# A change to a kernel

A Trainium2 kernel in Tile. Each change is traced through the code before it is run; then its result is given, and at the end why.

## The inputs

From the reference program:

~~~python
D_MODEL = 1024
BATCH = 1
SEQ = 512
DEPTH = 1
N_HEADS = 8
HEAD_DIM = 64
ATTN_WIDTH = N_HEADS * HEAD_DIM
MOBA_BLOCK = 256
MOBA_TOPK = 3
MOBA_Q_CHUNK = 64
POOL_WINDOWS = (2, 4, 8, 16)
POOL_GROUPS = len(POOL_WINDOWS)
POOL_WIDTH = D_MODEL // 2
POOL_GROUP_WIDTH = POOL_WIDTH // POOL_GROUPS
N_BRANCHES = 2
IN_WIDTH = 3 * ATTN_WIDTH + POOL_WIDTH + N_BRANCHES * D_MODEL
REL_BUCKETS = 32
REL_MAX_DIST = 128
N_EXPERT_GROUPS = 4
EXPERTS_PER_GROUP = 8
N_EXPERTS = N_EXPERT_GROUPS * EXPERTS_PER_GROUP
EXPERT_TOPK = 2
D_EXPERT = D_MODEL // 2
N_MOD = 6
EPS = 1e-6
NEG_INF = -1e30
kernel_name = "hybrid_moba_pool_hmoe_adaln_block"
_drawn_inputs = setup_inputs
def setup_inputs(seed: int = 0) -> dict:
    key = jax.random.key(seed)
    ks = jax.random.split(key, 22)
    f32 = jnp.float32
    D = D_MODEL
    PGW = POOL_GROUP_WIDTH
    def nrm(k, shape, s):
        return jax.random.normal(k, shape, f32) * s
    return {
        "x": nrm(ks[0], (BATCH, SEQ, D), 1.0),
        "c": nrm(ks[1], (BATCH, D), 1.0),
        "w_ada": nrm(ks[2], (DEPTH, D, N_MOD * D), 0.5 * D ** -0.5),
        "b_ada": nrm(ks[3], (DEPTH, N_MOD * D), 0.02),
        "norm1_g": 1.0 + nrm(ks[4], (DEPTH, D), 0.05),
        "w_in": nrm(ks[5], (DEPTH, D, IN_WIDTH), D ** -0.5),
        "b_gate": nrm(ks[6], (DEPTH, N_BRANCHES * D), 0.02),
        "rel_bias": nrm(ks[7], (REL_BUCKETS, N_HEADS), 0.5),
        "pool_w": nrm(ks[8], (DEPTH, POOL_GROUPS, PGW, PGW), PGW ** -0.5),
        "pool_scale": 1.0 + nrm(ks[9], (DEPTH, POOL_WIDTH), 0.1),
        "w_branch_attn": nrm(ks[10], (DEPTH, ATTN_WIDTH, D), ATTN_WIDTH ** -0.5),
        "w_branch_pool": nrm(ks[11], (DEPTH, POOL_WIDTH, D), POOL_WIDTH ** -0.5),
        "w_out": nrm(ks[12], (DEPTH, D, D), D ** -0.5),
        "norm2_g": 1.0 + nrm(ks[13], (DEPTH, D), 0.05),
        "w_router_group": nrm(ks[14], (DEPTH, D, N_EXPERT_GROUPS), D ** -0.5),
        "b_router_group": nrm(ks[15], (DEPTH, N_EXPERT_GROUPS), 0.01),
        "w_router_expert": nrm(ks[16], (DEPTH, D, N_EXPERTS), D ** -0.5),
        "b_router_expert": nrm(ks[17], (DEPTH, N_EXPERTS), 0.01),
        "w_expert_gate": nrm(ks[18], (DEPTH, N_EXPERTS, D, D_EXPERT), D ** -0.5),
        "w_expert_up": nrm(ks[19], (DEPTH, N_EXPERTS, D, D_EXPERT), D ** -0.5),
        "w_expert_down": nrm(ks[20], (DEPTH, N_EXPERTS, D_EXPERT, D), D_EXPERT ** -0.5),
        "norm_f_g": 1.0 + nrm(ks[21], (D,), 0.05),
    }
def setup_inputs(seed=0):
    import zlib
    import numpy as np
    out = dict(_drawn_inputs(seed))
    spreads = {}
    factors = {'b_ada': 3.203,
     'norm1_g': 4.895,
     'b_gate': 8.0,
     'rel_bias': 4.289,
     'pool_scale': 3.345,
     'norm2_g': 3.212,
     'b_router_group': 26.183,
     'b_router_expert': 8.0}
    for name, (base, spread) in spreads.items():
        noise = np.random.default_rng([zlib.crc32(name.encode()), seed]).standard_normal(out[name].shape)
        drawn = base * np.exp(spread * noise) if base else spread * noise
        out[name] = jnp.asarray(drawn.astype(out[name].dtype))
    for name, factor in factors.items():
        out[name] = (out[name] * factor).astype(out[name].dtype)
    return out
~~~

## The kernel

This version passes the check below. Parts that the changes do not touch are left out, as marked.

~~~python
import math
from contextlib import ExitStack
import numpy as np
import concourse.bass as bass
import concourse.tile as tile
from concourse import mybir
from concourse._compat import with_exitstack
F32 = mybir.dt.float32
F32R = mybir.dt.float32r
BF16 = mybir.dt.bfloat16
FP16 = mybir.dt.float16
I32 = mybir.dt.int32
U32 = mybir.dt.uint32
AF = mybir.ActivationFunctionType
ALU = mybir.AluOpType
AX = mybir.AxisListType
P = 128
S = 512
D = 1024
NT = S // P
KD = D // P
HEADS = 8
DH = 64
AW = HEADS * DH
KA = AW // P
WINDOWS = (2, 4, 8, 16)
BUCKETS = 32
MAX_DIST = 128
GROUPS = 4
PER_GROUP = 8
EXPERTS = GROUPS * PER_GROUP
DE = 512
KE = DE // P
CAP = 64
EPS = 1e-6
NEG = -1e30
PADU = 16
NR = 8 + EXPERTS
X_UP, W_UP = 1024.0, 32768.0
C_ID, C_IOTA, C_PM, C_TRI, C_RC = 0, 128, 193, 197, 325
C_W = 341
C_KEEP = 197
# ... lines 43 to 53 left out
    nf = np.maximum(n, 1).astype(np.float32)
# ... lines 55 to 70 left out
):
    nc = tc.nc
    def pool(name, side="left", **kw):
        stack = ExitStack()
        p = stack.enter_context(tc.tile_pool(name=name, side=side, reuse_waits="tile", **kw))
        return p, stack
    PS = bass.MemoryType.PSUM
    cp, cp_end = pool("cp", bufs=1)
    dp = ctx.enter_context(tc.tile_pool(name="dp", bufs=1, space=bass.MemoryType.DRAM))
    r1, r1_end = pool("r1", bufs=4)
# ... lines 81 to 83 left out
    c4, c4_end = pool("c4", bufs=5)
    ra, ra_end = pool("ra", bufs=1)
    def mid(shape, dt, name):
        return c4.tile(shape, dt, tag="c4", name=name)
    def tiny(kind, shape, dt, name):
        return tp.tile(shape, dt, tag=kind, name=name)
    x2 = x[0]
    out2 = out[0]
# ... lines 92 to 96 left out
    def psm(name):
        return ps0.tile([P, 512], F32, tag="misc", bufs=2, name=name)
    NPR = 52
    prow = ra.tile([NPR, P], F32, name="prow")
    nc.scalar.dma_start(prow[0:8, :], c[0].rearrange("(k p) -> k p", p=P))
    ct = cp.tile([P, C_KEEP], F32, name="ct")
# ... lines 103 to 109 left out
    xt = st.tile([P, NT, D], F32, name="xt")
# ... lines 111 to 113 left out
    STEPS = [(0, 1), (1, 1), (2, 1), (3, 1), (4, 2), (6, 2)]
    rings, first = [r1, r0], []
    def load0(shape, name, *parts):
        t = rings[0].tile(shape, F32, tag="r", name=name)
        rings.reverse()
        for at_, src in parts:
            nc.sync.dma_start(t[at_], src.rearrange("(k p) n -> p k n", p=P))
        return t
# ... lines 122 to 130 left out
    neghalf = cp.tile([P, 1], F32, name="neghalf")
    ones = cp.tile([P, P], BF16, name="ones")
    ident16 = cp.tile([P, P], FP16, name="ident16")
    onesf = ra.tile([P, 32], F32, name="onesf")
    cpad = ra.tile([P, KD, 32], F32, name="cpad")
    def load_cols(w, name, col, nk, n=512):
        ts = []
        for k0 in range(0, nk, 4):
            t = r1.tile([P, 4, n], F32, tag="r", name=f"{name}_{k0}")
            nc.sync.dma_start(
                t, w[k0 * P : (k0 + 4) * P, col : col + n].rearrange("(k p) n -> p k n", p=P)
            )
            ts.append(t)
        return ts
    def rstd_of(ss, name):
        ms = tiny("ms", [P, 1], F32, f"ms_{name}")
        nc.vector.tensor_scalar(ms, ss, 1.0 / D, EPS, op0=ALU.mult, op1=ALU.add)
        r = tiny("rs", [P, 1], F32, f"rs_{name}")
        nc.gpsimd.tensor_tensor(r, ms, neghalf, op=ALU.pow)
        return r
    xT = st.tile([P, KD, 512], F32, name="xT")
    sums = {}
    def x_square(i):
        sums[i] = tiny("ss", [P, 1], F32, f"ss1_{i}")
        junk = st.tile([P, D], BF16, tag="junk", name=f"junk{i}")
        nc.scalar.activation(junk, xt[:, i, :], AF.Square, accum_out=sums[i])
    def x_rstd(i):
        sums[i] = rstd_of(sums[i], f"n1_{i}")
    def x_scale(i):
        nc.vector.tensor_scalar_mul(xt[:, i, :], xt[:, i, :], sums[i])
    def x_turn(i):
        xi = xt[:, i, :]
        for h in range(2):
            tag = ("xT", "xT", "v0", "v1", "v2", "v3", "xT", "xT")[2 * i + h]
            ps = ps0.tile([P, 512], F32, tag=tag, bufs=2 if tag == "xT" else 1, name=f"xT_ps{i}_{h}")
# ... lines 166 to 172 left out
            else:
                nc.vector.tensor_copy(dst, src)
    def split(dst_h, dst_l, src, sub=nc.vector):
        nc.scalar.copy(dst_h, src)
        sub.tensor_sub(dst_l, src, dst_h.bitcast(F32))
    def mm3(ps, ah, al, bh, bl, start, stop):
        nc.tensor.matmul(ps, lhsT=ah, rhs=bh, start=start, stop=False)
        nc.tensor.matmul(ps, lhsT=ah, rhs=bl, start=False, stop=False)
        nc.tensor.matmul(ps, lhsT=al, rhs=bh, start=False, stop=stop)
    hTh = ra.tile([P, KD, 512], F32R, name="hTh")
    hTl = ra.tile([P, KD, 512], F32R, name="hTl")
    cols = ra.tile([P, 2, KD], F32, name="cols")
    ku_ps = []
    parts = {}
    def step_weights(k0, nk, wvk, ada):
        wh = mid([P, nk, 512], F32R, f"wvh{k0}")
        wl = mid([P, nk, 512], F32R, f"wvl{k0}")
        split(wh, wl, wvk[:, :, P : P + 512], nc.gpsimd if nk == 1 else nc.vector)
        kuh = st.tile([P, 2, 2, P], F32R, tag="kuh", bufs=2, name=f"kuh{k0}")
        kul = st.tile([P, 2, 2, P], F32R, tag="kul", bufs=2, name=f"kul{k0}")
        for n in range(2):
            split(kuh[:, 0:nk, n, :], kul[:, 0:nk, n, :], wvk[:, :, 640 * n : 640 * n + P], nc.gpsimd)
        parts[k0] = wh, wl, kuh, kul
    def step_sums(k0, nk, wvk, ada):
        aps, w = psm(f"ada_ps{k0}"), nk * P
        for v in range(2):
            for k in range(KD):
                g = 32 * (k % 4)
                nc.tensor.matmul(
                    aps[g : g + 32, v * w : v * w + w], lhsT=cpad[:, k, :], rhs=ada[v][:, k, :],
                    start=(k < 4), stop=(k >= KD - 4),
                )
        R = parts["R", k0] = st.tile([P, 512], F32, tag="R", bufs=2, name=f"R{k0}")
        nc.scalar.copy(R[:, 0:w], aps[:, 0:w])
        nc.vector.tensor_copy(R[:, w : 2 * w], aps[:, w : 2 * w])
    def step_cols(k0, nk, wvk, ada):
# ... lines 209 to 216 left out
        shift, scale = (cols[:, v, k0 : k0 + nk] for v in range(2))
        nc.vector.tensor_add(shift, cps[:, 0:nk], pcol[:, 36 + k0 : 36 + k0 + nk])
        nc.vector.tensor_add(scale, cps[:, nk : 2 * nk], pcol[:, 44 + k0 : 44 + k0 + nk])
        nc.vector.scalar_tensor_tensor(scale, scale, 1.0, pcol[:, 8 + k0 : 8 + k0 + nk], op0=ALU.add, op1=ALU.mult)
    def step_h(k0, nk, wvk, ada, ms=range(2)):
        for k in [k0 + m for m in ms if m < nk]:
            v = xT[:, k, :]
            nc.vector.tensor_scalar(v, v, cols[:, 1, k : k + 1], cols[:, 0, k : k + 1], op0=ALU.mult, op1=ALU.add)
            split(hTh[:, k, :], hTl[:, k, :], v)
    def step_v(k0, nk, wvk, ada, m, tiles):
        wh, wl, _, _ = parts[k0]
        k = k0 + m
        for i in tiles:
            ts_ = slice(i * P, (i + 1) * P)
            mm3(v_ps[i], hTh[:, k, ts_], hTl[:, k, ts_], wh[:, m, :], wl[:, m, :], k == 0, k == KD - 1)
    def step_ku(k0, nk, wvk, ada, m):
        _, _, kuh, kul = parts[k0]
        k = k0 + m
        for n in range(2):
            if k == 0:
                ku_ps.append(ps0.tile([P, 512], F32, tag="xT", bufs=2, name=f"ku_ps{n}"))
            mm3(ku_ps[n], kuh[:, m, n, :], kul[:, m, n, :], hTh[:, k, :], hTl[:, k, :], k == 0, k == KD - 1)
    with tc.manual_schedule(engines={getattr(mybir.EngineType, n) for n in ("PE", "Activation", "DVE", "Pool")}):
# ... lines 240 to 248 left out
        ccol = ra.tile([P, 8], F32, name="ccol")
        nc.vector.tensor_copy(ccol, pc_ps[:, 0:8])
        th = ra.tile([P, 8], F32, name="th")
        nc.scalar.activation(th, ccol, AF.Tanh, scale=0.5)
        x_rstd(1)
        nc.vector.tensor_scalar_mul(ccol, ccol, 0.5)
        cact = cp.tile([P, KD], F32, name="cact")
# ... lines 256 to 270 left out
        pcol = ra.tile([P, NPR], F32, name="pcol")
        nc.vector.tensor_copy(pcol, pc_ps[:, 0:NPR])
        x_turn(3)
        v_ps = [ps0.tile([P, 512], F32, tag=f"v{i}", name=f"v_ps{i}") for i in range(NT)]
# ... lines 275 to 293 left out
        bgh = ra.tile([P, 16], F32, name="bgh")
        nc.vector.tensor_scalar_mul(bgh, pcol[:, 16:32], 0.5)
    oneh = r0.tile([BUCKETS + 1, 640 + HEADS], F32, tag="r", name="oneh")
# ... lines 297 to 300 left out
    bias_sb = st.tile([HEADS, 640], F32, name="bias_sb")
    for c0, n in ((0, 512), (512, 128)):
# ... lines 303 to 305 left out
    bias_d = dp.tile([HEADS, 640], F32, name="bias_d")
    nc.gpsimd.dma_start(bias_d, bias_sb)
    bias_s = dp.tile([HEADS, P, 640], F32, name="bias_s")
# ... lines 309 to 314 left out
    for which, off, wb in (("p", D, w_branch_pool[0]), ("a", 0, w_branch_attn[0])):
        for cc in range(0, 8, 2):
            t = r1.tile([P, KD, 256], F32, tag="r", name=f"z{which}{cc}")
# ... lines 318 to 326 left out
    at, at_end = pool("at", side="right", bufs=1)
    yAh = ya.tile([P, 4, 512], F32R, name="yAh")
    yAl = ya.tile([P, 4, 512], F32R, name="yAl")
    vsb = at.tile([P, NT, AW], F32, name="vsb")
    qT = at.tile([P, 4, 512], F32, name="qT")
    kT = at.tile([P, 4, 512], F32, name="kT")
    yPh = at.tile([P, 4, 512], F32R, name="yPh")
    yPl = at.tile([P, 4, 512], F32R, name="yPl")
    ct1 = at.tile([P, C_W - C_KEEP], F32, name="ct1")
    pw = at.tile([P, 4, P], F32, name="pw")
    nc.sync.dma_start(ct1, consts[:, C_KEEP:])
    nc.sync.dma_start(pw, pool_w[0].rearrange("g c d -> c g d"))
    tri = cp.tile([P, P], BF16, name="tri")
# ... lines 340 to 342 left out
    def utile(name):
        return au.tile([P, PADU + S], F32, tag="u", bufs=4, name=name)
# ... lines 345 to 352 left out
    def job(name, raws, ccol, nk, rh, rl):
        place[name] = len(jobs)
        jobs.append((name, raws, ccol, nk, rh, rl))
# ... lines 356 to 365 left out
    def prep(n):
        if n >= len(jobs) or n in ready:
            return
        name, raws, ccol, nk, _, _ = jobs[n]
        if nk == KD:
            wh, wl = mid([P, nk, P], F32R, f"{name}_h"), mid([P, nk, P], F32R, f"{name}_l")
        else:
            w2 = mid([P, 2, nk, P], F32R, f"{name}_hl")
            wh, wl = w2[:, 0], w2[:, 1]
        for g in range(nk // 4):
            split(wh[:, 4 * g : 4 * g + 4, :], wl[:, 4 * g : 4 * g + 4, :], raws[g][:, :, ccol : ccol + P])
        ready[n] = wh, wl
    def proj(name):
        n = place[name]
        prep(n)
        prep(n + 1)
        wh, wl = ready[n]
        _, _, _, nk, rh, rl = jobs[n]
        ps = ps1.tile([P, 512], F32, tag="pj", bufs=3, name=f"{name}_ps")
        for k in range(nk):
            mm3(ps, wh[:, k, :], wl[:, k, :], rh[:, k, :], rl[:, k, :], k == 0, k == nk - 1)
        return ps
    def qk_proj(hp):
        nc.scalar.mul(qT[:, hp, :], proj(f"q{hp}"), -(DH ** -0.5))
        if hp < 3:
            nc.vector.tensor_copy(kT[:, hp, :], proj(f"k{hp}"))
    def attention(hp):
        bts = []
        for e in range(2):
            bt = at.tile([P, 512], F32, tag="bt", bufs=2, name=f"bt{hp}_{e}")
# ... lines 396 to 399 left out
        y_ps = ps1.tile([P, 512], F32, tag="y", name=f"y{hp}")
        for i in range(NT):
            n = (i + 1) * P
            sps = [ps1.tile([P, 512], F32, tag="sc", bufs=2, name=f"s{hp}_{i}_{e}") for e in range(2)]
            for e in range(2):
                nc.tensor.matmul(
                    sps[e][:, 0:n], lhsT=qT[64 * e : 64 * e + 64, hp, i * P : (i + 1) * P],
                    rhs=kT[64 * e : 64 * e + 64, hp, 0:n], start=True, stop=True,
                )
            pts = []
            for e in range(2):
                s = at.tile([P, 512], F32, tag="sm", bufs=3, name=f"sm{hp}_{i}_{e}")
                mn = tiny("mx", [P, 1], F32, f"mn{hp}_{i}_{e}")
                nc.vector.tensor_tensor_reduce(
                    s[:, 0:n], sps[e][:, 0:n], bts[e][:, 512 - n : 512], scale=1.0, scalar=-NEG,
                    op0=ALU.add, op1=ALU.min, accum_out=mn,
                )
                l = tiny("l", [P, 1], F32, f"l{hp}_{i}_{e}")
                nc.scalar.activation(s[:, 0:n], s[:, 0:n], AF.Exp, bias=mn, scale=-1.0, accum_out=l)
                rl = tiny("rl", [P, 1], F32, f"rl{hp}_{i}_{e}")
                nc.vector.reciprocal(rl, l)
                nc.vector.tensor_scalar_mul(s[:, 0:n], s[:, 0:n], rl)
                tps = ps1.tile([P, 512], F32, tag="tp", bufs=2, name=f"tp{hp}_{i}_{e}")
                for j in range(i + 1):
                    nc.tensor.transpose(tps[:, j * P : (j + 1) * P], s[:, j * P : (j + 1) * P], ident)
                pt = at.tile([P, 512], F32, tag="pt", bufs=2, name=f"pt{hp}_{i}_{e}")
                if e == 0:
                    nc.scalar.copy(pt[:, 0:n], tps[:, 0:n])
                else:
                    nc.vector.tensor_copy(pt[:, 0:n], tps[:, 0:n])
                pts.append(pt)
            for j in range(i + 1):
                for e in range(2):
                    nc.tensor.matmul(
                        y_ps[64 * e : 64 * e + 64, i * P : (i + 1) * P],
                        lhsT=vsb[:, j, (2 * hp + e) * DH : (2 * hp + e + 1) * DH],
                        rhs=pts[e][:, j * P : (j + 1) * P], start=(j == 0), stop=(j == i),
                    )
        split(yAh[:, hp, :], yAl[:, hp, :], y_ps)
    pooled = {}
    def pool_in(g):
        w = WINDOWS[g]
        u = u0 if g == 0 else utile(f"u{g}")
        nc.gpsimd.memset(u[:, 0:PADU], 0.0)
        if g:
            nc.scalar.copy(u[:, PADU:], proj(f"u{g}"))
        a, sh = u, 1
        while sh < w:
# ... lines 448 to 452 left out
        d = utile(f"d{g}")[:, 0:S]
        nc.vector.scalar_tensor_tensor(d, a[:, PADU:], 1.0 / w, u[:, PADU:], op0=ALU.mult, op1=ALU.subtract)
        e = tiny("de", [P, 16], F32, f"de{g}")
        nc.vector.tensor_mul(e[:, 0 : w - 1], a[:, PADU : PADU + w - 1], ct1[:, C_RC - C_KEEP : C_RC - C_KEEP + w - 1])
        nc.vector.tensor_sub(d[:, 0 : w - 1], e[:, 0 : w - 1], u[:, PADU : PADU + w - 1])
        pooled[g] = d
    def pool_out(g):
        ps = ps1.tile([P, 512], F32, tag="pj", bufs=3, name=f"pw_ps{g}")
        nc.tensor.matmul(ps, lhsT=pw[:, g, :], rhs=pooled[g], start=True, stop=True)
        sc = pcol[:, 32 + g : 33 + g]
        nc.scalar.mul(yPh[:, g, :], ps, sc)
        nc.vector.scalar_tensor_tensor(
            yPl[:, g, :], ps, sc, yPh[:, g, :].bitcast(F32), op0=ALU.mult, op1=ALU.subtract
        )
    rows_d = [dp.tile([2, D], F32, name=f"rows_d{r}") for r in range(2)]
    gacc = {}
    def ada_step(n):
        r, k, v = n // 16, n // 2 % 8, n % 2
        if n % 16 == 0:
            g = gacc[r] = ga.tile([P, 2, D], F32, tag="gacc", name=f"gacc{r}")
# ... lines 473 to 476 left out
        t = mo.tile([P, D], F32, tag="ad", bufs=2, name=f"ada2_{n}")
        c0 = (2 * r + 2 + v) * D
        nc.sync.dma_start(t, wad[k * P : (k + 1) * P, c0 : c0 + D])
        g = gacc[r][:, v, :]
        if v and k % 2:
            nc.scalar.mul(t, t, cact[:, k : k + 1])
            nc.gpsimd.tensor_add(g, g, t)
        else:
            nc.vector.scalar_tensor_tensor(g, t, cact[:, k : k + 1], g, op0=ALU.mult, op1=ALU.add)
        if n % 16 == 15:
            ps = ps1.tile([P, 512], F32, tag="y", name=f"gs_ps{r}")
            for v in range(2):
                for h in range(2):
                    j = 32 * (2 * v + h)
                    nc.tensor.matmul(
                        ps[j : j + 32, :], lhsT=onesf, rhs=gacc[r][:, v, 512 * h : 512 * h + 512], start=True, stop=True
                    )
            t = ga.tile([P, 512], F32, tag="g", bufs=3, name=f"grow{r}")
            nc.scalar.copy(t, ps)
            nc.scalar.dma_start(rows_d[r].rearrange("v (h n) -> (v h) n", h=2), t[0:P:32, :])
    def gate(which, cc):
        g = ga.tile([P, 512], F32, tag="g", bufs=3, name=f"g{which}{cc}")
        b0 = cc if which == "a" else 8 + cc
        nc.scalar.activation(g, proj(f"z{which}{cc}"), AF.Tanh, bias=bgh[:, b0 : b0 + 1], scale=0.5)
        return g
    def gated(which, cc, dst, g=None):
        g = gate(which, cc) if g is None else g
        ps = proj(f"b{which}{cc}")
        nc.vector.scalar_tensor_tensor(g if dst is None else dst, g, 1.0, ps, op0=ALU.add, op1=ALU.mult)
        return g
    def pool_gated(h):
        for q in range(4):
            gated("p", 4 * h + q, mpool[h][:, q, :], zp0 if h == q == 0 else None)
            ada_step(8 * h + 2 * q)
            ada_step(8 * h + 2 * q + 1)
# ... lines 512 to 527 left out
    au_end.close()
    mo, mo_end = pool("mo", bufs=1)
    mpool = [mo.tile([P, 4, 512], F32, name=f"mpool{h}") for h in (1, 0)][::-1]
    pool_gated(0)
    attention(3)
    pool_gated(1)
    at_end.close()
    r2, r2_end = pool("r2", side="right", bufs=3)
    r3, r3_end = pool("r3", side="right", bufs=4)
    ctx.push(r2_end)
    ctx.push(r3_end)
    ring, count = [r2, r2, r2], [0]
    def load_tile(shape, src, name):
        t = ring[count[0] % len(ring)].tile(shape, F32, tag="r", name=name)
        if isinstance(src, list):
            for e, s_ in enumerate(src):
                nc.sync.dma_start(t[:, e], s_)
            count[0] += 1
            return t
        load = nc.sync.dma_start(t, src)
        if 8 <= count[0] < 18:
            tc.keep_in_program_order(load)
        count[0] += 1
        return t
    EXPERT_W = {"g": (w_expert_gate, 4), "u": (w_expert_up, 4), "d": (w_expert_down, 2)}
    def load_part(p, nm, half, dyn=None):
        w, nk = EXPERT_W[nm]
        ts = []
        for e in range(2):
            src = w[0, 2 * p + e] if dyn is None else w[0, bass.ds(dyn * 2 + e, 1)].rearrange("a k n -> (a k) n")
            src = src[half * nk * P : (half + 1) * nk * P].rearrange("(k p) n -> p k n", p=P)
            ts.append(load_tile([P, nk, 2048 // nk], src, f"e{nm}{p}_{e}_{half}"))
        return ts
    def of_parts(get):
        return {nm: lambda k, e, nk=nk, h=[get(nm, half) for half in range(2)]: h[k // nk][e][:, k % nk] for nm, (_, nk) in EXPERT_W.items()}
    def load_last(p):
        def two(nm, k0, nk, cs, name):
            src = [EXPERT_W[nm][0][0, 2 * p + e, k0 * P : (k0 + nk) * P, cs].rearrange("(k p) n -> p k n", p=P) for e in range(2)]
            return load_tile([P, 2, nk, cs.stop - cs.start], src, name)
        first = slice(0, 512)
        ts = {nm: [two(nm, k, 2, first, f"e{nm}{p}_{k}") for k in range(0, KD if nm != "d" else KE, 2)] for nm in "gud"}
        quarters = [two("d", 0, KE, slice(c0, c0 + 256), f"ed{p}_c{c0}") for c0 in (512, 768)]
        ws = {nm: lambda k, e, t=ts[nm]: t[k // 2][:, e, k % 2] for nm in "gu"}
        ws["d"] = lambda k, e, c0: (ts["d"][k // 2][:, e, k % 2] if c0 == 0 else quarters[c0 // 256 - 2][:, e, k])
        return ws
    PARTS = [(nm, half) for nm in "gud" for half in range(2)]
    loaded = {}
    wo = {}
    def load_out(t, kk):
        wo[t, kk] = r1.tile([P, 2, D], F32, tag="r", name=f"wo{t}_{kk}")
        nc.sync.dma_start(
            wo[t, kk], w_out[0, 2 * kk * P : (2 * kk + 2) * P, :].rearrange("(k p) n -> p k n", p=P)
        )
# ... lines 581 to 586 left out
    for t in range(2):
        mixh.append(r3.tile([P, KD, 256], F32R, tag="r", name=f"mixh{t}"))
        mixl.append(r3.tile([P, KD, 256], F32R, tag="r", name=f"mixl{t}"))
    for cc in range(8):
        g = gated("a", cc, None)
        (nc.vector if cc == 7 else nc.gpsimd).tensor_add(g, g, mpool[cc // 4][:, cc % 4, :])
        for t in range(2):
            split(mixh[t][:, cc, :], mixl[t][:, cc, :], g[:, 256 * t : 256 * t + 256])
# ... lines 595 to 610 left out
    r4, r4_end = pool("r4", bufs=1)
    ctx.push(r4_end)
    c4, c4_end = pool("c4b", bufs=1)
    ctx.push(c4_end)
    ring += [r4] + [r3] * 2 + [r1] * 4 + [r5a] + [r7] * 2 + [r5] * 2 + [r4s] + [r3] * 2
    rh, rh_end = pool("rh", bufs=1)
    ctx.push(rh_end)
    acc = rh.tile([P, NT, D], F32, name="acc")
    attn = [rh.tile([P, D], F32, tag="h2", bufs=NT, name=f"attn{i}") for i in range(NT)]
    h2 = []
    g1row = rh.tile([P, D], F32, tag="grow", name="g1row")
    ou, ou_end = pool("ou", bufs=1)
    oh0 = ou.tile([P, NT, P], FP16, name="oh0")
    Wt, Wt1 = (ou.tile([P, NT, EXPERTS], F32, name=f"Wt{n}") for n in range(2))
    for i in range(NT):
        nc.sync.dma_start(acc[:, i, :], x2[i * P : (i + 1) * P, :])
    nc.sync.dma_start(g1row, rows_d[0][0:1].broadcast_to([P, D]))
    g0.append(load_tile([P, 4, DE], w_expert_gate[0, 1, 512:1024].rearrange("(k p) n -> p k n", p=P), "eg0_1_1"))
    loaded[0, "g", 0], loaded[0, "g", 1] = g0[0:2], g0[2:4]
    for half in range(2):
# ... lines 631 to 635 left out
    def psj(name):
        return pj.tile([P, 512], F32, tag="pj", name=name)
    def psa(name):
        return pa.tile([P, 512], F32, tag="pa", name=name)
    def accv(i):
        return acc[:, i, :]
    wr = ou.tile([P, KD, NR], F32, name="wr")
    nc.gpsimd.memset(wr[:, :, 4:8], 0.0)
    nc.sync.dma_start(wr[:, :, 0:4], w_router_group[0].rearrange("(k p) e -> p k e", p=P))
    nc.sync.dma_start(wr[:, :, 8:NR], w_router_expert[0].rearrange("(k p) e -> p k e", p=P))
    rbias = ou.tile([P, NR], F32, name="rbias")
    nc.gpsimd.memset(rbias[:, 4:8], NEG)
    nc.sync.dma_start(rbias[:, 0:4], b_router_group.broadcast_to([P, 4]))
    nc.sync.dma_start(rbias[:, 8:NR], b_router_expert.broadcast_to([P, EXPERTS]))
    lg = ou.tile([P, NT, NR], F32, name="lg")
    def rt(shape, dt, name):
        return ou.tile(shape, dt, name=name)
# ... lines 653 to 662 left out
    ss2 = cp.tile([P, NT, 2], F32, name="ss2")
    def out_begin(t):
        alloc = psa if t == 0 else psj
        return [[alloc(f"o_ps{t}_{i}_{h}") for h in range(2)] for i in range(2)]
    def out_split(t, k):
        p = (c4, r5a, r5, r5, r4s)[(8 * t + k) % 5]
        if p is c4:
            wh, wl = c4.tile([P, D], F32R, tag="X", name=f"woh{t}_{k}"), c4.tile([P, D], F32R, tag="Y", name=f"wol{t}_{k}")
        else:
            w2 = p.tile([P, 2, D], F32R, tag="r", name=f"wohl{t}_{k}")
            wh, wl = w2[:, 0], w2[:, 1]
        split(wh, wl, wo[t, k // 2][:, k % 2, :])
        return wh, wl
    def out_tile(t, k, pss, i, wh, wl):
        a, b = mixh[t][:, k, i * P : (i + 1) * P], mixl[t][:, k, i * P : (i + 1) * P]
        for h in range(2):
            cs = slice(512 * h, 512 * h + 512)
            mm3(pss[i][h], a, b, wh[:, cs], wl[:, cs], k == 0, k == KD - 1)
    halves, AHEAD = {}, 3
    def out_ahead(n):
        if n < 2 * KD and n not in halves:
            halves[n] = out_split(n // KD, n % KD)
    def out_step(t, k, pss, tiles=(0, 1)):
        for n in range(AHEAD + 1):
            out_ahead(8 * t + k + n)
        for i in tiles:
            out_tile(t, k, pss, i, *halves[8 * t + k])
    posm = cp.tile([P, NT, EXPERTS], F32, name="posm")
    def residual(i, pss):
        for h in range(2):
            cs = slice(512 * h, 512 * h + 512)
            nc.vector.tensor_mul(attn[i][:, cs], pss[h], g1row[:, cs])
        for h in range(2):
            cs = slice(512 * h, 512 * h + 512)
            (nc.gpsimd if i < 3 else nc.vector).tensor_add(
                accv(i)[:, cs], accv(i)[:, cs], attn[i][:, cs]
            )
    def router(i):
        h2Ts = []
        for h in range(2):
# ... lines 703 to 707 left out
            h2T = tu.tile([P, 4, P], F32, tag="h2T", name=f"h2T_{i}_{h}")
# ... lines 709 to 719 left out
        ps = psa(f"lg_ps{i}")
# ... lines 721 to 727 left out
        ms = tiny("ms", [P, 1], F32, f"ms2_{i}")
# ... lines 729 to 732 left out
        nc.gpsimd.tensor_tensor(r, ms, neghalf, op=ALU.pow)
# ... lines 734 to 754 left out
    def normed(i):
        h2.append(rh.tile([P, 2, D], FP16, tag="h2", bufs=NT, name=f"h2_{i}"))
        for h in range(2):
            cs = slice(512 * h, 512 * h + 512)
            nc.scalar.activation(h2[i][:, 0, cs], accv(i)[:, cs], AF.Copy, scale=rstd2[i])
            nc.vector.scalar_tensor_tensor(
                h2[i][:, 1, cs], accv(i)[:, cs], rstd2[i], h2[i][:, 0, cs], op0=ALU.mult, op1=ALU.subtract
            )
# ... lines 763 to 775 left out
    def affine(dst, src, k):
        a, b = a2col[:, k : k + 1], s2col[:, k : k + 1]
        if k % 2:
            nc.vector.tensor_scalar(dst, src, a, b, op0=ALU.mult, op1=ALU.add)
        else:
            nc.scalar.activation(dst, src, AF.Identity, bias=b, scale=a)
    def gather_part(p, ps, i, oh, ks):
        for k in ks:
            for a in range(2):
                nc.tensor.matmul(
                    ps[:, (k % 4) * P : (k % 4 + 1) * P], lhsT=h2[i][:, a, k * P : (k + 1) * P], rhs=oh[:, i, :],
                    start=(i == a == 0 and k == ks[0]), stop=(i == NT - 1 and a == 1 and k == ks[-1]),
                )
# ... lines 789 to 792 left out
    r24 = tu.tile([24, P], F32, tag="h2T", name="r24")
    nc.gpsimd.dma_start(r24[0:8, :], rows_d[1][0].rearrange("(k p) -> k p", p=P))
    nc.gpsimd.dma_start(r24[8:16, :], norm2_g[0].rearrange("(k p) -> k p", p=P))
    nc.gpsimd.dma_start(r24[16:24, :], rows_d[0][1].rearrange("(k p) -> k p", p=P))
    ps = psj("r24_ps")
    nc.tensor.transpose(ps[:, 0:24], r24, ident[0:24, 0:24])
    col24 = cp.tile([P, 24], F32, name="col24")
    nc.vector.tensor_copy(col24, ps[:, 0:24])
    a2col = cp.tile([P, KD], F32, name="a2col")
    nc.vector.tensor_scalar(a2col, col24[:, 0:8], 1.0, 1.0 / X_UP, op0=ALU.add, op1=ALU.mult)
    nc.vector.tensor_mul(a2col, a2col, col24[:, 8:16])
    s2col = col24[:, 16:24]
    s2b = [tu.tile([P, 4, P], F32, tag="h2T", name=f"s2b{h}") for h in range(2)]
    for h in range(2):
        nc.gpsimd.tensor_copy(s2b[h], s2col[:, 4 * h : 4 * h + 4].unsqueeze(2).broadcast_to([P, 4, P]))
    ps = psj("rb_ps")
    for k in range(KD):
        nc.tensor.matmul(ps[:, 0:NR], lhsT=s2b[k // 4][:, k % 4, :], rhs=wr[:, k, :], start=(k == 0), stop=(k == KD - 1))
    nc.vector.tensor_add(rbias, rbias, ps[:, 0:NR])
    nc.vector.tensor_tensor(wr, wr, a2col.unsqueeze(2).broadcast_to([P, KD, NR]), op=ALU.mult)
    for k in (KD - 2, KD - 1):
        out_step(0, k, pss[0])
    pss.append(out_begin(1))
    pos_ps = psa("pos_ps")[:, 0 : NT * EXPERTS].rearrange("p (i e) -> p i e", i=NT)
    lgs = {}
    out_step(1, 0, pss[1])
# ... lines 819 to 827 left out
    norm2(1, lgs[1])
    if True:
        out_step(1, 4, pss[1])
    normed(1)
# ... lines 832 to 837 left out
    def one_hot0(i):
        one_hot(posm[:, i : i + 1, 0:2], oh0[:, i : i + 1])
# ... lines 840 to 853 left out
    g2row = rh.tile([P, D], F32, tag="grow", name="g2row")
    nc.gpsimd.dma_start(g2row, rows_d[1][1:2].broadcast_to([P, D]))
    def gather_x(p, pm, oh):
        XT = c4.tile([P, KD, P], F32, tag="X", name=f"XT{p}")
        pss = [psa(f"XT_ps{p}_{h}") for h in range(2)]
        if p == 0:
            for i in range(NT):
                for h in range(2):
                    gather_part(p, pss[h], i, oh, range(4 * h, 4 * h + 4))
        else:
            one_hot(pm, oh)
        for h in range(2):
            if p != 0:
                for i in range(NT):
                    gather_part(p, pss[h], i, oh, range(4 * h, 4 * h + 4))
            for q in range(4):
                affine(XT[:, 4 * h + q, :], pss[h][:, q * P : (q + 1) * P], 4 * h + q)
        return XT
    def gather_w(p, oh, wsl):
        ps = psa(f"w_ps{p}")
        for i in range(NT):
            nc.tensor.matmul(
                ps[:, 0:4], lhsT=oh[i], rhs=wsl[:, i], start=(i == 0), stop=(i == NT - 1)
            )
        sw4 = tiny("sw4", [P, 4], F32, f"sw4_{p}")
        nc.vector.tensor_mul(sw4, ps[:, 0:4], ct[:, C_PM : C_PM + 4])
        sw = tiny("sw", [P, 1], F32, f"sw_{p}")
        nc.vector.tensor_reduce(sw, sw4, axis=AX.X, op=ALU.add)
        ps = psa(f"ohT_ps{p}")
        for i in range(NT):
            nc.tensor.matmul(ps[:, i * P : (i + 1) * P], lhsT=oh[i], rhs=ident16, start=True, stop=True)
        return sw, ps
    def gather_t(p, ps):
        ohT = ex.tile([P, S], F32R, tag="ohT", bufs=2, name=f"ohT{p}")
        nc.scalar.copy(ohT, ps)
        return ohT
    def gather(p, pm, wsl):
        oh = ex.tile([P, NT, P], FP16, tag="oh", name=f"oh{p}")
        XT = gather_x(p, pm, oh)
        sw, ps = gather_w(p, [oh[:, i, :] for i in range(NT)], wsl)
        return XT, gather_t(p, ps), sw
    def hidden(p, ws, XT):
        pss = []
        for nm in ("g", "u"):
            ps = psj(f"{nm}_ps{p}")
            for k in range(KD):
                for e in range(2):
                    nc.tensor.matmul(
                        ps[64 * e : 64 * e + 64, :], lhsT=XT[:, k, 64 * e : 64 * e + 64],
                        rhs=ws[nm](k, e), start=(k == 0), stop=(k == KD - 1),
                    )
            pss.append(ps)
        H = c4.tile([P, DE], F32, tag="Y", name=f"H{p}")
        nc.scalar.activation(H, pss[0], AF.Silu)
        nc.vector.tensor_mul(H, H, pss[1])
        return H
    def down(p, ws, H, sw):
        ps = psj(f"HT_ps{p}")
        for q in range(KE):
            nc.tensor.transpose(ps[:, q * P : (q + 1) * P], H[:, q * P : (q + 1) * P], ident)
        HT = ex.tile([P, KE, P], F32, tag="HT", name=f"HT{p}")
        nc.scalar.copy(HT, ps.rearrange("p (q t) -> p q t", q=KE))
        pieces = [(0, 512), (512, 256), (768, 256)] if p == NP - 1 else [(0, 512), (512, 512)]
        for n, (c0, w) in enumerate(pieces):
            ps = psj(f"y_ps{p}_{n}")[:, 0:w]
            for k in range(KE):
                for e in range(2):
                    rhs = ws["d"](k, e, c0) if p == NP - 1 else ws["d"](k, e)[:, c0 : c0 + w]
                    nc.tensor.matmul(
                        ps[64 * e : 64 * e + 64, :], lhsT=HT[:, k, 64 * e : 64 * e + 64],
                        rhs=rhs, start=(k == 0), stop=(k == KE - 1),
                    )
            cs = slice(c0, c0 + w)
            nc.vector.scalar_tensor_tensor(ps, ps, sw, g2row[:, cs], op0=ALU.mult, op1=ALU.mult)
            Y = c4.tile([P, 2, 512], F32R, tag="Y", name=f"Y{p}_{n}")[:, :, 0:w]
            split(Y[:, 0], Y[:, 1], ps)
            yield n, cs, Y
    def combine(p, ohT, Ys, nf=None):
        for n, cs, Y in Ys:
            for i in range(NT):
                ps = psa(f"c_ps{p}_{i}_{n}")[:, 0 : cs.stop - cs.start]
                nc.tensor.matmul(ps, lhsT=ohT[:, i * P : (i + 1) * P], rhs=Y[:, 0], start=True, stop=False)
                nc.tensor.matmul(ps, lhsT=ohT[:, i * P : (i + 1) * P], rhs=Y[:, 1], start=False, stop=True)
                nc.vector.tensor_add(accv(i)[:, cs], accv(i)[:, cs], ps)
                if nf is not None:
                    square(i, n, cs, p, nf)
    ssf = cp.tile([P, NT, 3], F32, name="ssf")
    os_ = {}
    def square(i, n, cs, p, nf):
        if n == 0:
            os_[i] = r1.tile([P, D], F32, tag="r", name=f"of{p}_{i}")
            nc.gpsimd.tensor_mul(os_[i][:, 0:512], accv(i)[:, 0:512], nf[:, 0:512])
        junk = ex.tile([P, 512], F32, tag="HT", name=f"junk{p}_{i}_{n}")
        nc.scalar.activation(junk[:, 0 : cs.stop - cs.start], accv(i)[:, cs], AF.Square, accum_out=ssf[:, i, n : n + 1])
    def load_norm_f(p):
        return load_tile([P, D], norm_f_g.unsqueeze(0).broadcast_to([P, D]), f"nf{p}")
    def final(p, nf):
        for i in range(NT):
            ms = tiny("ms", [P, 1], F32, f"msf{p}_{i}")
            nc.vector.tensor_reduce(ms, ssf[:, i, :], axis=AX.X, op=ALU.add)
            nc.vector.tensor_scalar(ms, ms, 1.0 / D, EPS, op0=ALU.mult, op1=ALU.add)
            r = tiny("rs", [P, 1], F32, f"rsf{p}_{i}")
            nc.gpsimd.tensor_tensor(r, ms, neghalf, op=ALU.pow)
            o = os_[i]
            nc.scalar.activation(o[:, 0:512], o[:, 0:512], AF.Copy, scale=r)
            nc.vector.scalar_tensor_tensor(o[:, 512:], accv(i)[:, 512:], r, nf[:, 512:], op0=ALU.mult, op1=ALU.mult)
            nc.sync.dma_start(out2[i * P : (i + 1) * P, :], o)
    NP = EXPERTS // 2
    XT = gather_x(0, None, oh0)
    ws = of_parts(lambda nm, half: loaded.pop((0, nm, half)))
    H = hidden(0, ws, XT)
    ge = lg[:, :, 0:4]
    nc.vector.tensor_sub(ge, ge, g8[:, :, 0:1].broadcast_to([P, NT, 4]))
    nc.scalar.activation(ge, ge, AF.Exp)
    nc.vector.tensor_reduce(gs, ge, axis=AX.X, op=ALU.add)
    nc.vector.tensor_sub(d21, e8[:, :, 1], e8[:, :, 0])
    nc.scalar.activation(d21, d21, AF.Exp)
    nc.vector.reciprocal(gs, gs)
    nc.vector.tensor_scalar_add(den, d21, 1.0)
# ... lines 973 to 980 left out
    W2 = cp.tile([P, NT, 2, EXPERTS], FP16, name="W2")
    nc.gpsimd.tensor_copy(W2[:, :, 0], Wt)
    nc.gpsimd.tensor_sub(W2[:, :, 1], Wt, W2[:, :, 0])
    tot_ps = psa("tot_ps")
    for i in range(NT):
        nc.tensor.matmul(tot_ps[:, 0:EXPERTS], lhsT=ones, rhs=Mb[:, i, :], start=(i == 0), stop=(i == NT - 1))
    nc.vector.tensor_reduce(cmax, tot_ps[:, 0:EXPERTS], axis=AX.X, op=ALU.max)
    nc.vector.tensor_scalar(
        step_, iota[:, 1 : 1 + nmore], float(cap), cmax, op0=ALU.mult, op1=ALU.is_lt
    )
    nc.vector.tensor_reduce(rounds, step_, axis=AX.X, op=ALU.add)
    rounds_i = cp.tile([P, 1], I32, name="rounds_i")
    nc.vector.tensor_copy(rounds_i, rounds)
    sw, ps = gather_w(0, [oh0[:, i, :] for i in range(NT)], W2[:, :, :, 0:2])
    tu_end.close()
    ou_end.close()
    ex, ex_end = pool("ex", bufs=1)
    ctx.push(ex_end)
    r6, r6_end = pool("r6", bufs=1)
    ctx.push(r6_end)
    ring.append(r6)
    for nm, half in PARTS[3:]:
        loaded[1, nm, half] = load_part(1, nm, half)
    gats = [(XT, gather_t(0, ps), sw)]
    for p in range(NP):
        if p + 2 == NP:
            nf = load_norm_f(NP)
        if 0 < p < NP - 1:
            for nm, half in PARTS:
                if p + 2 < NP:
                    loaded[p + 1, nm, half] = load_part(p + 1, nm, half)
            if p + 2 == NP:
                ws_last = load_last(p + 1)
        XT, ohT, sw = gats[p]
        last = p + 1 == NP
        if p:
            ws = ws_last if last else of_parts(lambda nm, half: loaded.pop((p, nm, half)))
            H = hidden(p, ws, XT)
        if p < NP - 1:
            gats.append(gather(p + 1, posm[:, :, 2 * p + 2 : 2 * p + 4], W2[:, :, :, 2 * p + 2 : 2 * p + 4]))
        combine(p, ohT, down(p, ws, H, sw), nf if last else None)
    final(NP, nf)
    rv = nc.values_load(rounds_i[0:1, 0:1], min_val=0, max_val=nmore)
    with tc.If(rv > 0):
        pm_d = dp.tile([P, NP, NT, 2], F32, name="pm_d")
        wt_d = dp.tile([P, NP, NT, 2, 2], FP16, name="wt_d")
        wt_r = ex.tile([P, NP, NT, 2, 2], FP16, tag="HT", name="wt_r")
        for i in range(NT):
            nc.vector.tensor_copy(wt_r[:, :, i], W2[:, i].rearrange("p a (q e) -> p q a e", e=2))
        nc.sync.dma_start(wt_d, wt_r)
        with tc.For_i(0, rv, 1):
            nc.vector.tensor_scalar_add(posm, posm, -float(cap))
            pm_r = ex.tile([P, NP, NT, 2], F32, tag="HT", name="pm_r")
            nc.vector.tensor_copy(pm_r, posm.rearrange("p i (q e) -> p q i e", e=2))
            nc.sync.dma_start(pm_d, pm_r)
            with tc.For_i(0, NP, 1) as q:
                pm = tiny("pm", [P, 1, NT, 2], F32, "pm")
                nc.sync.dma_start(pm, pm_d[:, bass.ds(q, 1)])
                wsl = tiny("wsl", [P, 1, NT, 2, 2], FP16, "wsl")
                nc.sync.dma_start(wsl, wt_d[:, bass.ds(q, 1)])
                ws = of_parts(lambda nm, half: load_part("x", nm, half, dyn=q))
                XT, ohT, sw = gather("x", pm[:, 0], wsl[:, 0])
                H = hidden("x", ws, XT)
                combine("x", ohT, down("x", ws, H, sw))
        nf = load_norm_f("x")
        for n, c0, w in ((0, 0, 512), (1, 512, 256), (2, 768, 256)):
            for i in range(NT):
                square(i, n, slice(c0, c0 + w), "x", nf)
        final("x", nf)
_INS = [
    "x", "c", "w_ada", "b_ada", "norm1_g", "w_in", "b_gate", "rel_bias", "pool_w", "pool_scale",
    "w_branch_attn", "w_branch_pool", "w_out", "norm2_g", "w_router_group", "b_router_group",
    "w_router_expert", "b_router_expert", "w_expert_gate", "w_expert_up", "w_expert_down", "norm_f_g",
]
_OUTS = [((1, S, D), "float32")]
def kernel(**inputs):
    import concourse.bacc as _bacc
    from concourse.bass_utils import run_bass_kernel_spmd as _run
    nc = _bacc.Bacc("TRN2", target_bir_lowering=False, num_devices=1)
    arrays, args = {}, []
    table, oneh = constants()
    given = [(n, inputs[n]) for n in _INS] + [("consts", table), ("onehot", oneh)]
    for name, a in given:
        a = np.ascontiguousarray(a)
        arrays[f"in_{name}_dram"] = a
        args.append(nc.dram_tensor(f"in_{name}_dram", a.shape, mybir.dt.from_np(a.dtype), kind="ExternalInput").ap())
    for i, (shape, dtype) in enumerate(_OUTS):
        dt = mybir.dt.from_np(np.dtype(dtype))
        args.append(nc.dram_tensor(f"out_{i}_dram", shape, dt, kind="ExternalOutput").ap())
    with tile.TileContext(nc, schedule_with_timeline_sim=True) as tc:
        block_kernel(tc, *args)
    r = _run(nc, [arrays], core_ids=[0])
    got = tuple(r.results[0][f"out_{i}_dram"] for i in range(len(_OUTS)))
    return got[0]
~~~

## The check

Each version is built for the chip and then run in the instruction-level simulator with its race detector on. The run must end, and the outputs must be finite and agree with the reference within bounds. A version can fail by a data race, a semaphore race, a deadlock, NaN or inf, wrong values, a read of memory that it has not written, or a refusal by the build. The simulator fills memory that was never written with NaN and refuses most reads of bytes that still belong to an earlier tile. Tile gives a tile its slot at its first write; tiles of one tag take their slots in the order in which the code first writes them, while other ready work may be reordered; a deadlock over slots is found when the kernel is built.

## Change 1, to the kernel above

~~~diff
--- before.py
+++ after.py
@@ -537,8 +537,10 @@
     ctx.push(r2_end)
     ctx.push(r3_end)
     ring, count = [r2, r2, r2], [0]
+    def ring_tile(shape, name):
+        return ring[count[0] % len(ring)].tile(shape, F32, tag="r", name=name)
     def load_tile(shape, src, name):
-        t = ring[count[0] % len(ring)].tile(shape, F32, tag="r", name=name)
+        t = ring_tile(shape, name)
         if isinstance(src, list):
             for e, s_ in enumerate(src):
                 nc.sync.dma_start(t[:, e], s_)
@@ -907,57 +909,119 @@
         nc.scalar.activation(H, pss[0], AF.Silu)
         nc.vector.tensor_mul(H, H, pss[1])
         return H
-    def down(p, ws, H, sw):
+    def turn_h(p, H):
         ps = psj(f"HT_ps{p}")
         for q in range(KE):
             nc.tensor.transpose(ps[:, q * P : (q + 1) * P], H[:, q * P : (q + 1) * P], ident)
         HT = ex.tile([P, KE, P], F32, tag="HT", name=f"HT{p}")
         nc.scalar.copy(HT, ps.rearrange("p (q t) -> p q t", q=KE))
-        pieces = [(0, 512), (512, 256), (768, 256)] if p == NP - 1 else [(0, 512), (512, 512)]
-        for n, (c0, w) in enumerate(pieces):
-            ps = psj(f"y_ps{p}_{n}")[:, 0:w]
-            for k in range(KE):
-                for e in range(2):
-                    rhs = ws["d"](k, e, c0) if p == NP - 1 else ws["d"](k, e)[:, c0 : c0 + w]
-                    nc.tensor.matmul(
-                        ps[64 * e : 64 * e + 64, :], lhsT=HT[:, k, 64 * e : 64 * e + 64],
-                        rhs=rhs, start=(k == 0), stop=(k == KE - 1),
-                    )
-            cs = slice(c0, c0 + w)
-            nc.vector.scalar_tensor_tensor(ps, ps, sw, g2row[:, cs], op0=ALU.mult, op1=ALU.mult)
-            Y = c4.tile([P, 2, 512], F32R, tag="Y", name=f"Y{p}_{n}")[:, :, 0:w]
+        return HT
+    def down(p, n, HT, rhs, w):
+        ps = psj(f"y_ps{p}_{n}")[:, 0:w]
+        for k in range(KE):
+            for e in range(2):
+                nc.tensor.matmul(
+                    ps[64 * e : 64 * e + 64, :], lhsT=HT[:, k, 64 * e : 64 * e + 64],
+                    rhs=rhs(k, e), start=(k == 0), stop=(k == KE - 1),
+                )
+        return ps
+    def scaled(ps, sw, cs):
+        nc.vector.scalar_tensor_tensor(ps, ps, sw, g2row[:, cs], op0=ALU.mult, op1=ALU.mult)
+    def back(p, n, i, ohT, Y):
+        ps = psa(f"c_ps{p}_{i}_{n}")[:, 0 : Y.shape[2]]
+        for a in range(2):
+            nc.tensor.matmul(ps, lhsT=ohT[:, i * P : (i + 1) * P], rhs=Y[:, a], start=(a == 0), stop=(a == 1))
+        return ps
+    def add(i, cs, ps):
+        nc.vector.tensor_add(accv(i)[:, cs], accv(i)[:, cs], ps)
+    def down_combine(p, ws, H, ohT, sw):
+        HT = turn_h(p, H)
+        for n in range(2):
+            cs = slice(512 * n, 512 * n + 512)
+            ps = down(p, n, HT, lambda k, e: ws["d"](k, e)[:, cs], 512)
+            scaled(ps, sw, cs)
+            Y = c4.tile([P, 2, 512], F32R, tag="Y", name=f"Y{p}_{n}")
             split(Y[:, 0], Y[:, 1], ps)
-            yield n, cs, Y
-    def combine(p, ohT, Ys, nf=None):
-        for n, cs, Y in Ys:
             for i in range(NT):
-                ps = psa(f"c_ps{p}_{i}_{n}")[:, 0 : cs.stop - cs.start]
-                nc.tensor.matmul(ps, lhsT=ohT[:, i * P : (i + 1) * P], rhs=Y[:, 0], start=True, stop=False)
-                nc.tensor.matmul(ps, lhsT=ohT[:, i * P : (i + 1) * P], rhs=Y[:, 1], start=False, stop=True)
-                nc.vector.tensor_add(accv(i)[:, cs], accv(i)[:, cs], ps)
-                if nf is not None:
-                    square(i, n, cs, p, nf)
-    ssf = cp.tile([P, NT, 3], F32, name="ssf")
+                add(i, cs, back(p, n, i, ohT, Y))
+    ssf = cp.tile([P, NT, 2], F32, name="ssf")
+    msf = cp.tile([P, NT], F32, name="msf")
     os_ = {}
-    def square(i, n, cs, p, nf):
-        if n == 0:
-            os_[i] = r1.tile([P, D], F32, tag="r", name=f"of{p}_{i}")
-            nc.gpsimd.tensor_mul(os_[i][:, 0:512], accv(i)[:, 0:512], nf[:, 0:512])
-        junk = ex.tile([P, 512], F32, tag="HT", name=f"junk{p}_{i}_{n}")
-        nc.scalar.activation(junk[:, 0 : cs.stop - cs.start], accv(i)[:, cs], AF.Square, accum_out=ssf[:, i, n : n + 1])
+    def gain(i, p, nf):
+        os_[i] = ring_tile([P, D], f"of{p}_{i}")
+        count[0] += 1
+        nc.gpsimd.tensor_mul(os_[i][:, 0:512], accv(i)[:, 0:512], nf[:, 0:512])
+    def square(i, h, junk):
+        nc.scalar.activation(junk, accv(i)[:, 512 * h : 512 * h + 512], AF.Square, accum_out=ssf[:, i, h : h + 1])
+    def mean0(i):
+        nc.vector.tensor_scalar(msf[:, i : i + 1], ssf[:, i, 0:1], 1.0 / D, EPS, op0=ALU.mult, op1=ALU.add)
     def load_norm_f(p):
         return load_tile([P, D], norm_f_g.unsqueeze(0).broadcast_to([P, D]), f"nf{p}")
-    def final(p, nf):
-        for i in range(NT):
-            ms = tiny("ms", [P, 1], F32, f"msf{p}_{i}")
-            nc.vector.tensor_reduce(ms, ssf[:, i, :], axis=AX.X, op=ALU.add)
-            nc.vector.tensor_scalar(ms, ms, 1.0 / D, EPS, op0=ALU.mult, op1=ALU.add)
-            r = tiny("rs", [P, 1], F32, f"rsf{p}_{i}")
-            nc.gpsimd.tensor_tensor(r, ms, neghalf, op=ALU.pow)
-            o = os_[i]
-            nc.scalar.activation(o[:, 0:512], o[:, 0:512], AF.Copy, scale=r)
-            nc.vector.scalar_tensor_tensor(o[:, 512:], accv(i)[:, 512:], r, nf[:, 512:], op0=ALU.mult, op1=ALU.mult)
-            nc.sync.dma_start(out2[i * P : (i + 1) * P, :], o)
+    def final(i, p, nf):
+        ms = tiny("ms", [P, 1], F32, f"msf{p}_{i}")
+        nc.vector.scalar_tensor_tensor(ms, ssf[:, i, 1:2], 1.0 / D, msf[:, i : i + 1], op0=ALU.mult, op1=ALU.add)
+        r = tiny("rs", [P, 1], F32, f"rsf{p}_{i}")
+        nc.gpsimd.tensor_tensor(r, ms, neghalf, op=ALU.pow)
+        o = os_[i]
+        nc.scalar.activation(o[:, 0:512], o[:, 0:512], AF.Copy, scale=r)
+        nc.vector.scalar_tensor_tensor(o[:, 512:], accv(i)[:, 512:], r, nf[:, 512:], op0=ALU.mult, op1=ALU.mult)
+        nc.sync.dma_start(out2[i * P : (i + 1) * P, :], o)
+    def last_pair(p, ws, H, ohT, sw, nf):
+        cols_ = (slice(0, 512), slice(512, 768), slice(768, 1024))
+        junk = [ring_tile([P, 2, 512], "junk")[:, n] for n in range(2)]
+        count[0] += 1
+        Ys = []
+        for n, cs in enumerate(cols_):
+            w = cs.stop - cs.start
+            if n < 2:
+                t = ring[count[0] % len(ring)].tile([P, 4, 512], F32R, tag="r", name=f"Y{p}_{n}")
+                count[0] += 1
+            Ys.append(t[:, 0:2, 0:w] if n < 2 else t[:, 2:4, 0:w])
+        HT = turn_h(p, H)
+        def y(n):
+            return down(p, n, HT, lambda k, e: ws["d"](k, e, cols_[n].start), cols_[n].stop - cols_[n].start)
+        def copy(n, ps):
+            nc.scalar.copy(Ys[n][:, 0], ps)
+        def sub(n, ps):
+            nc.vector.tensor_sub(Ys[n][:, 1], ps, Ys[n][:, 0].bitcast(F32))
+        def backs(n):
+            return [back(p, n, i, ohT, Ys[n]) for i in range(NT)]
+        with tc.manual_schedule(engines={getattr(mybir.EngineType, n) for n in ("PE", "Activation", "DVE", "Pool")}):
+            y0 = y(0)
+            scaled(y0, sw, cols_[0])
+            copy(0, y0)
+            sub(0, y0)
+            y1 = y(1)
+            scaled(y1, sw, cols_[1])
+            copy(1, y1)
+            c0 = backs(0)
+            add(0, cols_[0], c0[0])
+            sub(1, y1)
+            gain(0, p, nf)
+            square(0, 0, junk[0])
+            for i in range(1, NT):
+                add(i, cols_[0], c0[i])
+                gain(i, p, nf)
+                if i < 3:
+                    square(i, 0, junk[i % 2])
+            y2 = y(2)
+            scaled(y2, sw, cols_[2])
+            copy(2, y2)
+            square(3, 0, junk[1])
+            c1 = backs(1)
+            add(0, cols_[1], c1[0])
+            add(1, cols_[1], c1[1])
+            sub(2, y2)
+            add(2, cols_[1], c1[2])
+            add(3, cols_[1], c1[3])
+            for i in range(NT):
+                mean0(i)
+            c2 = backs(2)
+            for i in range(NT):
+                add(i, cols_[2], c2[i])
+                square(i, 1, junk[i % 2])
+            for i in range(NT):
+                final(i, p, nf)
     NP = EXPERTS // 2
     XT = gather_x(0, None, oh0)
     ws = of_parts(lambda nm, half: loaded.pop((0, nm, half)))
@@ -1018,8 +1082,10 @@
             H = hidden(p, ws, XT)
         if p < NP - 1:
             gats.append(gather(p + 1, posm[:, :, 2 * p + 2 : 2 * p + 4], W2[:, :, :, 2 * p + 2 : 2 * p + 4]))
-        combine(p, ohT, down(p, ws, H, sw), nf if last else None)
-    final(NP, nf)
+        if last:
+            last_pair(p, ws, H, ohT, sw, nf)
+        else:
+            down_combine(p, ws, H, ohT, sw)
     rv = nc.values_load(rounds_i[0:1, 0:1], min_val=0, max_val=nmore)
     with tc.If(rv > 0):
         pm_d = dp.tile([P, NP, NT, 2], F32, name="pm_d")
@@ -1041,12 +1107,14 @@
                 ws = of_parts(lambda nm, half: load_part("x", nm, half, dyn=q))
                 XT, ohT, sw = gather("x", pm[:, 0], wsl[:, 0])
                 H = hidden("x", ws, XT)
-                combine("x", ohT, down("x", ws, H, sw))
+                down_combine("x", ws, H, ohT, sw)
         nf = load_norm_f("x")
-        for n, c0, w in ((0, 0, 512), (1, 512, 256), (2, 768, 256)):
-            for i in range(NT):
-                square(i, n, slice(c0, c0 + w), "x", nf)
-        final("x", nf)
+        for i in range(NT):
+            for h in range(2):
+                square(i, h, ex.tile([P, 512], F32, tag="HT", name=f"junkx{i}_{h}"))
+            mean0(i)
+            gain(i, "x", nf)
+            final(i, "x", nf)
 _INS = [
     "x", "c", "w_ada", "b_ada", "norm1_g", "w_in", "b_gate", "rel_bias", "pool_w", "pool_scale",
     "w_branch_attn", "w_branch_pool", "w_out", "norm2_g", "w_router_group", "b_router_group",
~~~

### Trace

1. The hunks, in order.
- Hunk 1: adds `ring_tile(shape, name)`, an F32 tile with tag "r" from `ring[count[0] % len(ring)]`; it does not advance `count`. `load_tile` calls it.
- Hunk 2a: `down`/`combine` become `turn_h`, `down`, `scaled`, `back`, `add`, `down_combine`. Tags "HT" (ex), "Y" (c4), PSUM "pj" and "pa".
- Hunk 2b: `ssf` goes from [P,4,3] to [P,4,2]; new `msf` [P,4]; `gain` takes `os_[i]` from the ring instead of r1; `square`, `mean0` and a per-tile `final`.
- Hunk 2c: `last_pair` with ring tiles `junk`, `Y15_0`, `Y15_1` and a manual schedule on PE, ACT, DVE, Pool.
- Hunk 3: p = 15 calls `last_pair`, the others `down_combine`.
- Hunk 4: the `If` tail uses the new helpers, with junk tiles of tag "HT".

2. `load_tile` keeps its own `count[0] += 1`, so every load through `nf15`'s neighbours and `load_last` lands in the same pool as before. `down_combine` issues the old sequence for pieces (0,512), (512,512); the lambda reads `cs` inside the same trip, and `Y.shape[2]` = 512.

3. Sum of squares. `square(i,0)` covers columns 0:512 after `add(i, cols_[0])`; square(3,0) comes after add(3). `square(i,1)` covers 512:1024 after `add(i, cols_[2])`, and all `cols_[1]` adds precede it. `mean0` gives ssf0/D + EPS; `final` adds ssf1/D. Total (s0+s1)/1024 + EPS, correct. Each `msf` column is written before `final` reads it.

4. The `junk` comprehension. `[ring_tile([P, 2, 512], "junk")[:, n] for n in range(2)]` calls `ring_tile` twice with one `count[0]`. It therefore makes two tiles, A and B, in the same pool under tag "r". `junk[0]` is A[:,0] and `junk[1]` is B[:,1]. The single `count[0] += 1` after it fits one tile, not two.

5. Lifetimes of A and B. A is written by square(0,0), (2,0), (0,1), (2,1). B is written by square(1,0), (3,0), (1,1), (3,1). The ACT queue is strict FIFO (the Trainium skill, "PSUM — Partial Sum Buffer"), and the manual schedule fixes the order A, B, A, B. B's first write needs a slot while A still has three later writes. With one slot, square(1,0) waits for A's release, which depends on square(2,0) queued behind it: a cycle. The question is how many slots that pool has.

6. Ring layout: indices 0-2 r2, 3 r4, 4-5 r3, 6-9 r1, 10 r5a, 11-12 r7, 13-14 r5, 15 r4s, 16-17 r3, 18 r6. The length is 19 after `ring.append(r6)`. Printed bufs: r2 3, r3 4, r1 4, r4 1, r6 1. These equal the number of ring positions of each pool. The pool lines of r5a, r7, r5 and r4s are left out.

7. Count at `last_pair`. Pair 0 has 6 parts × 2 = 12 loads, and pair 1 has 12. Pairs 2-14 are loaded at p = 1..13: 13 × 12 = 156. At p = 14 come `nf` (1) and `load_last` (4 + 4 + 2 + 2 = 12). Total 12 + 12 + 156 + 13 = 193. Some loads of pairs 0 and 1 are in left-out lines, so 193 assumes each goes through `load_tile` once. 193 mod 19 = 3 (190 = 10 × 19), which is r4 with `bufs=1`. Both junk tiles go to r4.

8. Cross-check of the neighbours. `nf` is at count 180 (index 9, r1). The g tiles are 181-184 (indices 10-13), the u tiles 185-188 (14-17), the d tiles 189-190 (18, 0), and the quarters 191-192 (1, 2). After junk, `Y15_0` is 194 (index 4, r3), `Y15_1` is 195 (5, r3), and `of15_0..3` are 196-199 (6-9, r1). This puts the `os_` tiles back in r1, where the passing code had them, which supports the count.

9. Pressure on r1. `nf` holds one of r1's 4 slots until `final(3)` reads `nf[:, 512:]`. `os_[0..2]` take the other three. `gain(3)` then needs a slot.
- A slot frees only by the stores in `final(0)` to `final(2)` or at the end of `nf`.
- `final(0)` needs the Pool `pow`, which the manual order puts after `gain(3)` on Pool. That would be a second cycle.
- The passing code conflicts with this. There too `nf` and four `os_` tiles come from r1, and the `os_[3]` write precedes `final`. It had no manual schedule, but `final(0)` could still be ordered ahead of the `os_[3]` write only if the scheduler moved it. With reordering of ready work that is possible: `final(0)` needs only the squares of tile 0, so the passing code resolves it.
- Under the manual schedule that freedom is removed on Pool. If the count is 193, the cycle gain(3) → store(0) → pow(0) → gain(3) holds.

10. If the count is shifted by one or more unseen loads:
- At 194 (index 4): junk A and B go to r3, `Y15_0` to r3 (5), `Y15_1` and `os_[0..2]` to r1 (6-9), and `os_[3]` to r5a (10), where `nf` (181) also sits. That pool has one ring position, and `nf` is live until `final(3)`.
- In general `nf` sits 13 counts before junk, so `nf` + 19 is junk + 6, the position of `os_[3]`. For any offset `os_[3]` wraps onto `nf`'s own ring position.
- Whether that blocks depends on the pool's other positions being dead. At 193 they are `os_[0..2]`, all live.

11. PSUM. y0 is freed after sub(0), y1 after sub(1), and y2 follows. `backs(0)` writes four "pa" tiles before any add, and adds 1-3 follow on DVE with no PE dependence other than c0. `backs(1)` needs c0's slots, freed by earlier adds. The bufs of pa are left out; with fewer slots, PE waits on adds that precede in DVE order, except that `scaled(y2)` needs y2, issued after c0 and before c1. No cycle appears here.

12. Operands and layout.
- `Ys[2]` is `Y15_1[:, 2:4, 0:256]`, disjoint from `Ys[1]`.
- [P,4,512] F32R is 8 KiB per partition, equal to the load tiles.
- `sub` has one PSUM input. `gain` on Pool touches SBUF only.
- copy and sub write each `Ys[n]` before `backs(n)` reads it.

13. Tail. Each trip runs square, mean0, gain and final in turn, so each `os_[i]` is short-lived, and `nf` "x" is one ring position earlier. Junk tiles of tag "HT" are written once each.

14. Weighing. Values, shapes and first writes check out. The first fault is at build. Two live junk tiles in r4 (`bufs=1`) are written in alternation on ACT in fixed order, and behind that `gain(3)` waits on r1 slots held by `nf` and `os_[0..2]`. Both rest on the count 193, which includes left-out loads but agrees with the r1 placement of `os_`. The forecast is a slot deadlock found at build.

Verdict before the run: it deadlocks (chance of passing: 10 in 100).

### Result

The version deadlocked.

~~~text
DeadlockException: Deadlock detected!
Tile junk_6786 (needed by I-6841, InstActivation from kernel.py::955) is waiting for a slot of tag 'r' of pool 'r4' (bufs=1); all of that tag's slots are held by junk_6785.
Tile of15_3_6847 (needed by I-6848, InstTensorTensor from kernel.py::953) is waiting for a slot of tag 'r' of pool 'r1' (bufs=4); all of that tag's slots are held by nf16_6515, of15_0_6835, of15_1_6839, of15_2_6843.
If the tiles on a line above must be live at the same time, raise bufs= for their tag or give some of them another tag.
  line 1138, in kernel: with tile.TileContext(nc, schedule_with_timeline_sim=True) as tc:
~~~

## Trying a fix

Steps 4, 5 and 9 found both waits: `junk_6786` on `r4` (`bufs=1`), held by `junk_6785`, and `of15_3_6847` on `r1`, held by `nf16_6515` and `of15_0` to `of15_2`. Repair: one junk tile with two halves, and `nf` loaded after `load_last`, outside `r1`.

~~~diff
--- before.py
+++ after.py
@@ -969,5 +969,6 @@
     def last_pair(p, ws, H, ohT, sw, nf):
         cols_ = (slice(0, 512), slice(512, 768), slice(768, 1024))
-        junk = [ring_tile([P, 2, 512], "junk")[:, n] for n in range(2)]
+        junk2 = ring_tile([P, 2, 512], "junk")
+        junk = [junk2[:, n] for n in range(2)]
         count[0] += 1
         Ys = []
@@ -1068,6 +1069,4 @@
     gats = [(XT, gather_t(0, ps), sw)]
     for p in range(NP):
-        if p + 2 == NP:
-            nf = load_norm_f(NP)
         if 0 < p < NP - 1:
             for nm, half in PARTS:
@@ -1076,4 +1075,5 @@
             if p + 2 == NP:
                 ws_last = load_last(p + 1)
+                nf = load_norm_f(NP)
         XT, ohT, sw = gats[p]
         last = p + 1 == NP
~~~

One tile fills `r4`. `load_last` now takes counts 180 to 191 and `nf` 192, index 2, in `r2` beside two quarters that fill its three slots. `of15_3` at 199 then follows the first g tile in `r1`, dead after `hidden`. Later counts stay unchanged. The risks are a tile size or slot count in the left-out pools, and a cycle over PSUM slots that the two waits hid; the printed order shows none, so a pass is likely. Chance of passing: 87 in 100.

The patched version passed the check.

The run confirms that one junk tile and the later `nf` load leave no slot cycle; it tested them only together, not on a chip. The patch cures the fault. It gives up the early load of `nf`, now issued behind the twelve loads of `load_last`; the manual order and the ring placement of the `of15` tiles stay. The slot counts of r5a, r7, r5 and r4s, which the forecast leaves open as left out, sufficed.

## Why change 1 failed

The first part of the rule is the message's: tiles of one tag that are live together cannot outnumber `bufs`. The second follows from the printed order: under a manual schedule a first write must not wait for a release that needs work ordered behind that write. In r4 that work is `square(2, 0)`, behind `square(1, 0)` on ACT. In r1 the release is a store on the sync queue, and it needs the `pow` of `final(0)`, which stands behind `gain(3)` on Pool. The kernel before the change wrote its square results to tag "HT" tiles, each written once. It also had `nf` and four `of` tiles in r1, but no manual schedule held `final` of tile 0 behind the fourth write.

On a chip. The build stops while the instructions are being ordered, so no program exists and nothing reaches a chip.

The trace in hindsight. Steps 4, 5, 7 and 9 decided it: two junk tiles at count 193, in r4, and the second cycle in r1. In the patched version the four `of15` tiles have r1's four slots to themselves once the earlier weight tiles are dead, since `nf` takes count 192, in r2. Step 2 misnames a tile, "`nf15`'s neighbours": `load_norm_f(NP)` with NP = 16 gives `nf16`. The count in step 7 rested on left-out loads of pairs 0 and 1, and step 8's support for it was a guess; the pools named in the message (r4, r1) confirm index 3 and rule out the shifted case of step 10. Step 11 rested on the left-out bufs of pa and pj; the message names neither, and the patched version keeps that order.

To carry over. When a change takes new tiles from a counted ring of pools, count every allocation (one inside a comprehension runs once per trip), reduce the counter modulo the ring length, and compare the tiles of one tag live together in each pool with its `bufs`. When a manual schedule is added, check that no first write waits for a release that needs work ordered behind that write, and follow the release through the other engines and the DMA queues.
